# A change to a kernel

A Trainium2 kernel in Tile. Each change is traced through the code before it is run; then its result is given, and at the end why.

## The inputs

From the reference program:

~~~python
D_MODEL = 1024
BATCH = 1
SEQ = 512
DEPTH = 1
HEAD_DIM = 64
MIX_WIDTH = D_MODEL
N_GROUPS = 4
GROUP_WIDTH = MIX_WIDTH // N_GROUPS
HEADS_PER_GROUP = GROUP_WIDTH // HEAD_DIM
FOX_HEADS = HEADS_PER_GROUP
MOBA_HEADS = HEADS_PER_GROUP
SB_HEADS = HEADS_PER_GROUP
SWA_HEADS = HEADS_PER_GROUP
SWA_KV_HEADS = SWA_HEADS // 2
SWA_KV_WIDTH = SWA_KV_HEADS * HEAD_DIM
QUERY_BLOCK = 128
MOBA_BLOCK = 256
MOBA_TOPK = 3
MOBA_QUERY_CHUNK = 32
SWA_WINDOW = 128
NUM_BUCKETS = 32
REL_MAX_DISTANCE = 1024
RMS_EPS = 1e-6
FORGET_BIAS_INIT = 2.0
NEG_INF = -1e30
ATTN_SCALE = HEAD_DIM ** -0.5
SPLIT_SIZES = (
    GROUP_WIDTH, GROUP_WIDTH, GROUP_WIDTH, FOX_HEADS, GROUP_WIDTH,
    GROUP_WIDTH, GROUP_WIDTH, GROUP_WIDTH, GROUP_WIDTH,
    GROUP_WIDTH, GROUP_WIDTH, GROUP_WIDTH, GROUP_WIDTH,
    GROUP_WIDTH, SWA_KV_WIDTH, SWA_KV_WIDTH, GROUP_WIDTH,
)
IN_WIDTH = sum(SPLIT_SIZES)
N_NSA_HEADS = 8
N_KV_HEADS = 2
GQA_GROUP = N_NSA_HEADS // N_KV_HEADS
N_BRANCHES = 3
def setup_inputs(seed=0):
    out = dict(first_inputs(seed))
    for name, value in second_inputs(seed + 1).items():
        if name != "x":
            out[name + "_2"] = value
    return out
def setup_inputs(seed=0):
    import zlib
    import numpy as np
    out = dict(_drawn_inputs(seed))
    spreads = {}
    factors = {'norm_gain': 5.256,
     'b_forget': 5.201,
     'fox_qk_gain': 8.0,
     'moba_qk_gain': 8.0,
     'swa_qk_gain': 8.0,
     'sinks': 64.0,
     'rel_bias': 6.99,
     'cmp_pos_k_2': 64.0,
     'gmlp_ln_b_2': 200.0,
     'rel_bias_2': 39.853,
     'norm_mix_pre_2': 8.0,
     'norm_mix_post_2': 21.85,
     'norm_ffn_pre_2': 8.0,
     'norm_ffn_post_2': 25.487,
     'cmp_w1_k_2': 8.0,
     'cmp_w2_k_2': 8.0,
     'cmp_pos_v_2': 8.0,
     'cmp_w1_v_2': 7.229,
     'cmp_w2_v_2': 4.146,
     'gmlp_ln_g_2': 64.0,
     'gmlp_b_s_2': 53.232}
    for name, (base, spread) in spreads.items():
        noise = np.random.default_rng([zlib.crc32(name.encode()), seed]).standard_normal(out[name].shape)
        drawn = base * np.exp(spread * noise) if base else spread * noise
        out[name] = jnp.asarray(drawn.astype(out[name].dtype))
    for name, factor in factors.items():
        out[name] = (out[name] * factor).astype(out[name].dtype)
    return out
~~~

## The kernel

This version passes the check below. Parts that the changes do not touch are left out, as marked.

~~~python
from contextlib import ExitStack
import numpy as np
import concourse.bass as bass
import concourse.tile as tile
from concourse import mybir
from concourse.masks import make_identity
F32 = mybir.dt.float32
F32R = mybir.dt.float32r
AF = mybir.ActivationFunctionType
ALU = mybir.AluOpType
AX = mybir.AxisListType
PSUM = bass.MemoryType.PSUM
DRAM = bass.MemoryType.DRAM
P = 128
S = 512
D = 1024
NT = 4
KT = 8
HD = 64
NEG = -1e30
BIG = 3e38
EPS = 1e-6
LN_EPS = 1e-5
SCALE = HD ** -0.5
# ... lines 25 to 42 left out
def run(steps):
    for _ in steps:
        pass
def chain(*parts):
    for p in parts:
        yield from p
def weave(main, side, ratio):
    credit = 0.0
    for _ in main:
# ... lines 52 to 55 left out
class Block:
# ... lines 57 to 67 left out
        self.small = pool("small", 4)
        self.acc = pool("acc", 2, space=PSUM)
        self.ps_s = pool("ps_s", 2, space=PSUM)
        self.ps_t = pool("ps_t", 2, space=PSUM)
        self.ps_o = pool("ps_o", 2, space=PSUM)
        self.dram = pool("dram", 1, space=DRAM)
    def split(self, hi, lo, src, he="a", le="v"):
        nc = self.nc
        if he == "a":
            nc.scalar.activation(hi, src, AF.Copy)
        else:
            nc.vector.tensor_copy(hi, src)
        eng = nc.vector if le == "v" else nc.gpsimd
        eng.tensor_tensor(lo, src, hi.bitcast(F32), op=ALU.subtract)
    def pin(self):
        self.tc.keep_in_program_order(self.nc.scalar.preload_act_table_set(NLE))
    def mm3(self, out, st, mv, first, last, skip=False):
        mm = self.nc.tensor.matmul
        mm(out, st[0], mv[0], start=first, stop=False, skip_group_check=skip)
        mm(out, st[0], mv[1], start=False, stop=False, skip_group_check=skip)
        mm(out, st[1], mv[0], start=False, stop=last, skip_group_check=skip)
    def rstd(self, ss, width, n, eps, name):
        nc = self.nc
        v = self.small.tile([P, n], F32, name=name + "_v", tag=f"v{n}")
        y = self.small.tile([P, n], F32, name=name + "_y", tag=f"y{n}")
        t = self.small.tile([P, n], F32, name=name + "_t", tag=f"t{n}")
        nc.vector.tensor_scalar(v, ss, 1.0 / width, eps, op0=ALU.mult, op1=ALU.add)
        nc.scalar.activation(t, v, AF.Ln)
        nc.scalar.activation(y, t, AF.Exp, scale=-0.5)
        nc.vector.tensor_tensor(t, y, y, op=ALU.mult)
        nc.vector.scalar_tensor_tensor(t, t, -0.5, v, op0=ALU.mult, op1=ALU.mult)
        nc.vector.scalar_tensor_tensor(y, t, 1.5, y, op0=ALU.add, op1=ALU.mult)
        return y
    def weights(self, srcs, kt, ncols, le=None):
        nc = self.nc
        raw = self.wraw.tile([P, 1024], F32, name="raw")
# ... lines 104 to 109 left out
        for ap, c0, w in srcs:
# ... lines 111 to 116 left out
    def col_src(self, w, ranges):
        v = w.rearrange("(k p) c -> p k c", p=P)
        def src(k0, k1):
            out, c = [], 0
            for a, b in ranges:
                out.append((v[:, k0:k1, a:b], c, b - a))
                c += b - a
            return out
        return src, sum(b - a for a, b in ranges)
    def wstat_steps(self, src, ncols, xt, evac, chunks=((0, 4), (4, 8))):
        nb = ncols // P
        banks = [self.acc.tile([P, S], F32, name="accw", tag="acc") for _ in range(nb)]
        for ci, (k0, k1) in enumerate(chunks):
            hi, lo = self.weights(src(k0, k1), k1 - k0, ncols)
            for c in range(nb):
                for k in range(k0, k1):
                    cs = slice(c * P, (c + 1) * P)
                    self.mm3(banks[c], (hi[:, k - k0, cs], lo[:, k - k0, cs]),
                             (xt[0][:, k, :], xt[1][:, k, :]),
                             ci == 0 and k == k0, ci == len(chunks) - 1 and k == k1 - 1)
                if ci == len(chunks) - 1:
                    evac(c, banks[c])
            yield
    def wstat(self, *args, **kw):
        run(self.wstat_steps(*args, **kw))
    def xstat_steps(self, src, xt, evac, chunks=((0, 4), (4, 8)), koff=0):
        banks = [self.acc.tile([P, 2, 256], F32, name="accx", tag="acc") for _ in range(2)]
        for ci, (k0, k1) in enumerate(chunks):
            hi, lo = self.weights(src(k0, k1), k1 - k0, 256)
            last = ci == len(chunks) - 1
            for tb in range(NT):
                for k in range(k0, k1):
                    ts = slice(tb * P, (tb + 1) * P)
                    kk = k - koff
                    st = (xt[0][:, kk, ts], xt[1][:, kk, ts])
                    self.mm3(banks[tb // 2][:, tb % 2, :], st, (hi[:, k - k0, :], lo[:, k - k0, :]),
                             ci == 0 and tb % 2 == 0 and k == k0, last and k == k1 - 1, skip=True)
                if last and tb % 2 == 1:
                    evac(tb // 2, banks[tb // 2])
            yield
    def xstat(self, *args, **kw):
        run(self.xstat_steps(*args, **kw))
    def xstat_full(self, src, ncols, xt, evac, chunks=((0, 3), (3, 6), (6, 8)), koff=0):
        ws = {}
        for k0, k1 in chunks:
            hi, lo = self.weights(src(k0, k1), k1 - k0, ncols)
            for k in range(k0, k1):
                ws[k] = hi[:, k - k0, :], lo[:, k - k0, :]
        for tb in range(NT):
            bank = self.acc.tile([P, 512], F32, name="accf", tag="acc")
            ts = slice(tb * P, (tb + 1) * P)
            for i, k in enumerate(ws):
                st = xt[0][:, k - koff, ts], xt[1][:, k - koff, ts]
                self.mm3(bank[:, :ncols], st, ws[k], i == 0, i == len(ws) - 1)
            evac(tb, bank[:, :ncols])
    def wide_weights(self, pool, w, k0, k1, tag="wide"):
        v = w.rearrange("(k p) c -> p k c", p=P)
        nk = k1 - k0
        hi = pool.tile([P, nk, D], F32R, name="wideh", tag=tag + "h")
        lo = pool.tile([P, nk, D], F32R, name="widel", tag=tag + "l")
        step = 1024 // nk
        for c in range(0, D, step):
            with self.tc.high_priority(offset=self.ahead):
                raw = self.wraw.tile([P, 1024], F32, name="raw")
                r3 = raw.rearrange("p (k c) -> p k c", k=nk)
                self.nc.sync.dma_start(r3, v[:, k0:k1, c:c + step])
                self.split(hi[:, :, c:c + step], lo[:, :, c:c + step], r3)
        return hi, lo
    def wide(self, wts, k0, evac, xt):
        hi, lo = wts
        nk = hi.shape[1]
        for tb in range(NT):
# ... lines 189 to 196 left out
    def transpose_rows(self, tb, rows, xt):
        nc = self.nc
        for j in range(2):
            pt = self.ps_t.tile([P, 4, P], F32, name="ptx", tag="t")
# ... lines 201 to 212 left out
    def norm_transpose(self, tb, row, gain, xt, pool):
        nc = self.nc
        xn = pool.tile([P, D], F32, name="xn", tag="xn")
        ss = self.small.tile([P, 1], F32, name="ss", tag="ss")
        nc.scalar.activation(xn, row, AF.Square, accum_out=ss)
# ... lines 218 to 220 left out
    def stack_q(self, pool, tp, half, scale):
        nc = self.nc
        q = pool.tile([P, S], F32R, name="qs", tag="qs")
        a = slice(half * 64, half * 64 + 64)
        b = slice(64 - half * 64, 128 - half * 64)
        sc = scale if isinstance(scale, float) else scale[a]
        nc.scalar.activation(q[a], tp[a], AF.Identity, scale=sc)
        nc.vector.scalar_tensor_tensor(q[b], tp[a], sc, q[a].bitcast(F32), op0=ALU.mult, op1=ALU.subtract)
        return q
    def stack_k(self, pool, tp, half, scale):
        nc = self.nc
        kh = pool.tile([P, S], F32R, name="kh", tag="kh")
        kl = pool.tile([P, S], F32R, name="kl", tag="kl")
        a = slice(half * 64, half * 64 + 64)
        b = slice(64 - half * 64, 128 - half * 64)
        sc = scale if isinstance(scale, float) else scale[a]
        nc.scalar.activation(kh[a], tp[a], AF.Identity, scale=sc)
        nc.vector.scalar_tensor_tensor(kl[a], tp[a], sc, kh[a].bitcast(F32), op0=ALU.mult, op1=ALU.subtract)
        nc.vector.tensor_copy(kh[b], kh[a].bitcast(F32))
        nc.vector.tensor_copy(kl[b], kl[a].bitcast(F32))
        return kh, kl
    def softmax_rows(self, pool, q, k, bias, nm, sm, name, extra=None):
        nc, mm = self.nc, self.nc.tensor.matmul
        ps = []
        for qb in range(NT):
            n = (qb + 1) * P
            s = self.ps_s.tile([P, 512], F32, name="s", tag="s")
            qs = slice(qb * P, (qb + 1) * P)
            mm(s[:, :n], q[:, qs], k[0][:, :n], start=True, stop=False)
            mm(s[:, :n], q[:, qs], k[1][:, :n], start=False, stop=extra is None)
            if extra is not None:
                mm(s[:, :n], extra[0], extra[1][:, :n], start=False, stop=True)
            p = pool.tile([P, n], F32, name="p", tag=f"p{qb}")
            nc.vector.tensor_tensor_reduce(p, s[:, :n], bias[:, n - 1::-1], -1.0, BIG,
                                           ALU.add, ALU.min, nm[:, qb:qb + 1])
            nc.scalar.activation(p, p, AF.Exp, bias=nm[:, qb:qb + 1], scale=-1.0,
                                 accum_out=sm[:, qb:qb + 1])
            ps.append(p)
        return ps
    def pv_causal(self, pool, ps, r, v, o, first, last):
        nc, mm = self.nc, self.nc.tensor.matmul
        for qb in range(NT):
            nc.gpsimd.tensor_scalar(ps[qb], ps[qb], r[:, qb:qb + 1], 1.0, op0=ALU.mult, op1=ALU.mult)
        for kb in range(NT):
            n = (NT - kb) * P
            t = self.ps_t.tile([P, 512], F32, name="pt", tag="t")
            for qb in range(kb, NT):
                nc.tensor.transpose(t[:, (qb - kb) * P:(qb - kb + 1) * P], ps[qb][:, kb * P:(kb + 1) * P], self.ident)
            th = pool.tile([P, n], F32R, name="th", tag=f"th{kb}")
            tl = pool.tile([P, n], F32R, name="tl", tag=f"tl{kb}")
            self.split(th, tl, t[:, :n])
            mm(o[:, kb * P:], v(kb), th, start=first and kb == 0, stop=False, skip_group_check=True)
            mm(o[:, kb * P:], v(kb), tl, start=False, stop=last and kb == NT - 1, skip_group_check=True)
    def fold(self, pool, o, half, dst):
        nc = self.nc
        a = slice(half * 64, half * 64 + 64)
        b = slice(64 - half * 64, 128 - half * 64)
        t = pool.tile([P, S], F32, name="fold", tag="fold")
        nc.scalar.activation(t[a], o[b], AF.Copy)
        nc.vector.tensor_tensor(dst[a], o[a], t[a], op=ALU.add)
    def constants(self):
        nc, c = self.nc, self.const
        self.ident = c.tile([P, P], F32, name="ident")
        make_identity(nc, self.ident)
        self.ident_r = c.tile([P, P], F32R, name="ident_r")
        nc.vector.tensor_copy(self.ident_r, self.ident)
    def bias_lines(self, pool, lines, pick, rel_bias, rel_bias_2):
# ... lines 288 to 293 left out
        for j in range(2):
            for c0, c1 in ((0, 512), (512, LINE)):
                n = c1 - c0
                oh = pool.tile([34, 512], F32, name="oh", tag="p3")
                nc.gpsimd.dma_start(oh[:, :n], lines[:, j, c0:c1])
                pl = self.ps_s.tile([P, 512], F32, name="pl", tag="s")
                nc.tensor.matmul(pl[0:8, :n], tabs[:, j, :], oh[:, :n], start=True, stop=True)
                row = pool.tile([8, 512], F32, name="row", tag="p3")
                nc.vector.tensor_copy(row[:, :n], pl[0:8, :n])
                nc.gpsimd.dma_start(self.lines[8 * j:8 * j + 8, c0:c1], row[:, :n])
    def toeplitz(self, dst, line, w):
        base = self.lines[line:line + 1, 0:1]
        src = bass.AP(base.tensor, base.offset, [[1, P], [1, w]])
        self.nc.gpsimd.dma_start(dst, src)
def first_block(B, x_in, x, xpool, norm_gain, w_in, b_forget, fox_qk_gain, moba_qk_gain, swa_qk_gain, sinks, w_out, bias_lines):
    nc, tc = B.nc, B.tc
    mm = nc.tensor.matmul
    st = ExitStack()
    pool = lambda name, bufs: st.enter_context(tc.tile_pool(name=name, bufs=bufs, reuse_waits="tile"))
    xt = B.new_xt("a", "hn1")
    xr = x_in.rearrange("(t p) d -> p t d", p=P)
    with tc.tile_pool(name="n1", bufs=2, reuse_waits="tile") as np1:
        nc.sync.dma_start(x[:, 0, :], xr[:, 0, :])
        gain = B.gain_rows(np1, norm_gain[0], "gain")
        for tb in range(1, NT):
            nc.sync.dma_start(x[:, tb, :], xr[:, tb, :])
        B.constants()
        for tb in range(NT):
            B.norm_transpose(tb, x[:, tb, :], gain, xt, np1)
    w_in = w_in[0]
    cst = pool("c1", 1)
    bf = B.const.tile([P, 4], F32, name="bf")
    nc.gpsimd.dma_start(bf, b_forget[0].partition_broadcast(P))
    gq = B.const.tile([P, 6], F32, name="gq")
    for j, g in enumerate((fox_qk_gain, moba_qk_gain, swa_qk_gain)):
        for h in range(2):
            nc.gpsimd.dma_start(gq[64 * h:64 * h + 64, 2 * j:2 * j + 2], g[0].rearrange("g d -> d g"))
        nc.vector.tensor_scalar(gq[:, 2 * j:2 * j + 1], gq[:, 2 * j:2 * j + 1], SCALE, None, op0=ALU.mult)
    sk = B.const.tile([P, 4], F32, name="sk")
    nc.gpsimd.dma_start(sk, sinks[0].partition_broadcast(P))
    nsk = B.const.tile([P, 4], F32, name="nsk")
    nc.vector.tensor_scalar(nsk, sk, -1.0, None, op0=ALU.mult)
    gp = pool("gp1", 1)
    y = gp.tile([P, KT, S], F32, name="y")
    stp = pool("st1", 4)
    vp = pool("v1", 2)
    pp = pool("p1", 2)
    tp = pool("t1", 1)
    qp = pool("q1", 1)
    bp = pool("b1", 2)
    fp = pool("f1", 3)
    zero = tp.tile([P, 512], F32, name="zero", tag="th0")
    nc.gpsimd.memset(zero, 0.0)
    one = tp.tile([P, 512], F32, name="one", tag="tl0")
    nc.gpsimd.memset(one, 1.0)
    cmask = bp.tile([P, 512], F32, name="cmask", tag="bias")
    nc.gpsimd.affine_select(cmask, zero, [[1, 512]], ALU.is_ge, NEG, base=-127, channel_multiplier=1)
    upper = pp.tile([P, 512], F32, name="upper", tag="p3")
    nc.gpsimd.affine_select(upper, one, [[1, 512]], ALU.is_ge, 0.0, base=0, channel_multiplier=-1)
    smask = B.const.tile([P, P], F32R, name="smask")
    nc.gpsimd.affine_select(smask, zero[:, :P], [[1, P]], ALU.is_gt, NEG, base=0, channel_multiplier=-1)
    nones = cst.tile([P, P], F32R, name="nones")
    nc.vector.tensor_scalar(nones, one[:, :P], -1.0, None, op0=ALU.mult)
    ntri = cst.tile([P, P], F32R, name="ntri")
    nc.gpsimd.affine_select(ntri, nones.bitcast(F32), [[-1, P]], ALU.is_ge, 0.0, base=0, channel_multiplier=1)
    sel = cst.tile([P, 4, P], F32R, name="sel")
    nc.gpsimd.affine_select(sel, zero.rearrange("p (a b) -> p a b", a=4), [[-1, 4], [0, P]], ALU.not_equal, -1.0,
                            base=0, channel_multiplier=1)
    nc.gpsimd.affine_select(sel, sel.bitcast(F32), [[-1, 4], [0, P]], ALU.not_equal, -1.0, base=-32, channel_multiplier=1)
    def v_evac(vs, nh, off):
        def evac(i, bank):
            src = bank[:, :, off:off + nh * HD].rearrange("p t (h d) -> p t h d", d=HD)
            for t in range(2):
                B.split(vs[:, 2 * i + t, :, 0:HD], vs[:, 2 * i + t, :, HD:], src[:, t])
        return evac
    def norm_heads(raw, bank, nh, off):
        sq = qp.tile([P, 2, 256], F32, name="sq", tag="sq")
        w = nh * HD
        nc.scalar.activation(raw, bank[:, :, off:off + w], AF.Copy)
        nc.scalar.activation(sq[:, :, :w], bank[:, :, off:off + w], AF.Square)
        ss = B.small.tile([P, 2 * nh], F32, name="hss", tag=f"hss{nh}")
        nc.vector.tensor_reduce(ss.rearrange("p (t h) -> p t h", t=2),
                                sq[:, :, :w].rearrange("p t (h d) -> p t h d", d=HD), axis=AX.X, op=ALU.add)
        r = B.rstd(ss, HD, 2 * nh, EPS, "hr")
        for t in range(2):
# ... lines 379 to 396 stand in the diff
            folded[h // 2] = fp.tile([P, S], F32, name="fh", tag="fh")
        B.fold(qp, o, h % 2, folded[h // 2])
    def gate_pair(p):
# ... lines 400 to 416 stand in the diff
    la = cst.tile([P, NT, 4], F32, name="la")
    nc.scalar.activation(la, lg, AF.Abs)
    nc.scalar.activation(la, la, AF.Exp, scale=-1.0)
    nc.scalar.activation(la, la, AF.Ln, bias=1.0)
    for c0 in (0, 32):
        nc.vector.scalar_tensor_tensor(lf[:, :, c0:c0 + 4], lg, 0.0, la, op0=ALU.min, op1=ALU.subtract)
    pc = B.ps_s.tile([P, 512], F32, name="pc", tag="s")
    for tb in range(NT):
        mm(pc[0:36, tb * P:], lf[:, tb, :], upper[:, :S - tb * P], start=tb == 0, stop=tb == NT - 1, skip_group_check=True)
    cn = cst.tile([P, S], F32R, name="cn")
    ct = qp.tile([P, S], F32R, name="ct", tag="fold")
    nc.vector.memset(cn.bitcast(F32), 0.0)
# ... lines 429 to 582 stand in the diff
                 cmp_w2_k, cmp_pos_v, cmp_w1_v, cmp_w2_v, ln_g, ln_b, w_s, b_s, w_out, w_gate_up, w_down, out):
    nc, tc = B.nc, B.tc
    mm = nc.tensor.matmul
    w_in = w_in[0]
    wts, yt = first
    sta, stb = ExitStack(), ExitStack()
    def open_pool(st, name, bufs, **kw):
        return st.enter_context(tc.tile_pool(name=name, bufs=bufs, reuse_waits="tile", **kw))
    bpool = open_pool(sta, "bp", 1)
    uvp = open_pool(sta, "uv", 1)
    xt = (bpool.tile([P, KT, S], F32R, name="hn2h", tag="bh"), bpool.tile([P, KT, S], F32R, name="hn2l", tag="bl"))
    x2d = B.dram.tile([P, NT, D], F32, name="x2d")
    with tc.tile_pool(name="n2", bufs=2, reuse_waits="tile") as np2:
        gain = B.gain_rows(np2, norm_mix_pre[0], "gain2")
        def add_x(tb, j, bank):
            v = x[:, tb, 512 * j:512 * (j + 1)]
            nc.vector.tensor_tensor(v, v, bank, op=ALU.add)
            if j == 1:
                B.norm_transpose(tb, x[:, tb, :], gain, xt, np2)
                nc.sync.dma_start(x2d[:, tb, :], x[:, tb, :])
        B.wide(wts, 6, add_x, yt)
    xpool.close()
    c2 = open_pool(stb, "c2", 1)
    vs = c2.tile([P, NT, 4, P], F32R, name="vsw")
    gl = c2.tile([P, NT, 24], F32, name="gl")
    def vg(tb, bank):
        B.split(vs[:, tb, :, 0:HD], vs[:, tb, :, HD:], bank[:, 0:256].rearrange("p (h d) -> p h d", d=HD))
        nc.scalar.activation(gl[:, tb, :], bank[:, 256:280], AF.Copy)
    src, n = B.col_src(w_in, [(896, 1024), (1152, 1304)])
    B.xstat_full(src, n, xt, vg)
    ga = c2.tile([P, NT, 24], F32, name="ga")
    nc.scalar.activation(ga, gl, AF.Abs)
    nc.scalar.activation(ga, ga, AF.Exp, scale=-1.0)
    nc.vector.tensor_scalar(ga, ga, 1.0, None, op0=ALU.add)
    nc.vector.reciprocal(ga, ga)
    nc.vector.tensor_scalar(gl, gl, 0.0, None, op0=ALU.min)
    nc.scalar.activation(gl, gl, AF.Exp)
    nc.vector.tensor_tensor(gl, gl, ga, op=ALU.mult)
    kch = c2.tile([P, 64], F32R, name="kch")
    kcl = c2.tile([P, 64], F32R, name="kcl")
    vcr = c2.tile([P, 2, 4, P], F32R, name="vcr")
    nc.gpsimd.memset(vcr.bitcast(F32), 0.0)
    kvp = open_pool(stb, "kv2", 4)
    qsp = open_pool(stb, "qs2", 6)
    ks = {}
    src, n = B.col_src(w_in, [(768, 896), (1024, 1152)])
    def keys(c, bank):
        for g in range(2):
            ks[c, g] = B.stack_k(kvp, bank, g, 1.0)
    def queries(g, qs):
        src, _ = B.col_src(w_in, [(g * 256, (g + 1) * 256)])
        return B.wstat_steps(src, 256, xt, lambda c, bank: qs.extend(B.stack_q(qsp, bank, h, SCALE) for h in range(2)))
    with tc.tile_pool(name="cmp", bufs=1, side="right", reuse_waits="tile") as cp:
        zz, pos, w2 = [], [], []
        for j, (pe, w) in enumerate(((cmp_pos_k, cmp_w2_k), (cmp_pos_v, cmp_w2_v))):
            pl = cp.tile([16, P], F32, name=f"pl{j}")
            nc.gpsimd.dma_start(pl, pe[0].rearrange("(m two) d -> m (two d)", two=2))
            pt = B.ps_t.tile([P, 512], F32, name="ptp", tag="t")
            nc.tensor.transpose(pt[:, 0:16], pl, B.ident[0:16, 0:16])
            po = cp.tile([P, 16], F32, name=f"pos{j}")
            nc.vector.tensor_copy(po, pt[:, 0:16])
            pos.append(po)
            ww = cp.tile([P, 2, 2, HD], F32, name=f"w2{j}")
            for dup in range(2):
                nc.gpsimd.dma_start(ww[:, :, dup, :], w[0].rearrange("(k p) d -> p k d", p=P))
            w2.append(ww)
        def tokens(c, bank):
            zf = cp.tile([P, 2, 8, 2, 32], F32, name="zf", tag="zf")
            nc.gpsimd.memset(zf[:, 1, :, :, 31:32], 0.0)
            for half in range(2):
                ni = 32 - half
                for g in range(2):
                    tok = bank[64 * g:64 * g + 64, :].rearrange("p (i m a) -> p a m i", m=8, a=2)
                    for par in range(2):
                        r = slice(64 * par, 64 * par + 64)
                        nc.vector.tensor_tensor(
                            zf[r, half, :, g, 0:ni], tok[:, par, :, half:],
                            pos[c][r, 8 * half:8 * half + 8].unsqueeze(2).to_broadcast([64, 8, ni]), op=ALU.add)
            z = cp.tile([P, 16, 2, 64], F32R, name=f"zz{c}")
            zv = zf.rearrange("p h m g i -> p (h m) (g i)")
            B.split(z[:, :, 0, :], z[:, :, 1, :], zv)
            zz.append(z)
        tsrc, _ = B.col_src(w_in, [(512, 768)])
        B.wstat(tsrc, 256, xt, tokens)
        def hidden():
            hs = cp.tile([64, 2, 256], F32, name="hs")
            for j, w1 in enumerate((cmp_w1_k, cmp_w1_v)):
                bank = B.ps_o.tile([P, 512], F32, name="hid", tag="o")
                wsrc, _ = B.col_src(w1[0], [(0, 256)])
                for ch in range(4):
                    hi, lo = B.weights(wsrc(4 * ch, 4 * ch + 4), 4, 256, "v")
                    for k in range(4):
                        kk = 4 * ch + k
                        st = zz[j][:, kk, :, :].rearrange("p a b -> p (a b)")
                        mm(bank[:, 0:256], st, hi[:, k, :], start=kk == 0, stop=False)
                        mm(bank[:, 0:256], st, lo[:, k, :], start=False, stop=kk == 15)
                    yield
                hl = cp.tile([64, 256], F32, name="hl", tag="hl")
                nc.scalar.activation(hl, bank[64:128, 0:256], AF.Copy)
                nc.vector.tensor_tensor(hs[:, j, :], bank[0:64, 0:256], hl, op=ALU.add)
            nc.scalar.activation(hs, hs, AF.Gelu_apprx_tanh)
            B.pin()
            for j in range(2):
                pt = B.ps_t.tile([P, 512], F32, name="pth", tag="t")
                for k in range(2):
                    nc.tensor.transpose(pt[:, 64 * k:64 * k + 64], hs[:, j, k * P:(k + 1) * P], B.ident[0:64, 0:64])
                if j == 0:
                    ht = cp.tile([P, 2, 64], F32, name="ht")
                    nc.vector.tensor_copy(ht, pt[:, 0:128].rearrange("p (k i) -> p k i", k=2))
                    pk = B.ps_t.tile([P, 512], F32, name="pk", tag="t")
                    for k in range(2):
                        mm(pk[:, 0:64], w2[0][:, k, :, :].rearrange("p a b -> p (a b)"), ht[:, k, :], start=k == 0, stop=k == 1)
                    B.split(kch, kcl, pk[:, 0:64])
                else:
                    hr = cp.tile([P, 2, 2, 4, 32], F32, name="hr")
                    for r in range(4):
                        nc.vector.tensor_copy(hr[:, :, :, r, :], pt[:, 0:128].rearrange("p (k g i) -> p k g i", k=2, g=2))
                    for g in range(2):
                        pv = B.ps_t.tile([P, 512], F32, name="pv", tag="t")
# ... lines 702 to 708 left out
        side = hidden()
        weave(chain(B.wstat_steps(src, 256, xt, keys), queries(0, qs0)), side, 2.0)
        run(side)
    bp = open_pool(stb, "b2", 5)
    pp = open_pool(stb, "p2", 2)
    tp = open_pool(stb, "t2", 1)
    qp = open_pool(stb, "q2", 1)
    mn = B.big.tile([P, 2, 4, S], F32R, name="mixn", tag="al")
    gv = gl.rearrange("p t (h b) -> p t h b", b=3)
    def attend(g, qs):
        bias = []
# ... lines 720 to 722 left out
            m = bp.tile([P, 512], F32, name="bias", tag="bias")
# ... lines 724 to 727 left out
        ps = B.ps_s.tile([P, NT, 4, 32], F32, name="sc", tag="s")
        for qb in range(NT):
# ... lines 730 to 737 left out
        nc.vector.tensor_reduce(cm, pc, axis=AX.X, op=ALU.max)
        nc.vector.tensor_scalar(cm, cm, -1e29, None, op0=ALU.max)
        nc.vector.tensor_tensor(pc, pc, cm.unsqueeze(2).to_broadcast([P, 16, 32]), op=ALU.subtract)
        nc.scalar.activation(pc, pc, AF.Exp)
        nc.vector.tensor_reduce(cs, pc, axis=AX.X, op=ALU.add)
# ... lines 743 to 746 left out
        nc.vector.tensor_tensor(pc, pc, cs.unsqueeze(2).to_broadcast([P, 16, 32]), op=ALU.mult)
        t = B.ps_t.tile([P, 512], F32, name="ptc", tag="t")
        for qb in range(NT):
# ... lines 750 to 754 left out
        for r in range(4):
# ... lines 756 to 759 left out
            for br in range(2):
                nm = B.small.tile([P, 4], F32, name="nm", tag="nm")
                sm = B.small.tile([P, 4], F32, name="sm", tag="sm")
                pr = B.softmax_rows(pp, qs[r], ks[br, g], bias[r], nm, sm, "n")
# ... lines 764 to 778 left out
    def uv_in(dst, c0):
        for j in range(2):
            src, _ = B.col_src(w_in, [(c0 + 256 * j, c0 + 256 * (j + 1))])
            yield from B.xstat_steps(src, xt, lambda i, bank: nc.scalar.activation(
                dst[:, 2 * i:2 * i + 2, 256 * j:256 * (j + 1)], bank, AF.Copy))
    def gmlp():
# ... lines 785 to 789 left out
        for tb in range(NT):
# ... lines 791 to 798 left out
        for tb in range(NT):
            sq = qp.tile([P, 512], F32, name="vsq", tag="pcs")
# ... lines 801 to 809 left out
        for tb in range(NT):
# ... lines 811 to 814 left out
        for j in range(2):
# ... lines 816 to 821 left out
            wt = c2.tile([P, 2, 4, P], F32R, name="wt", tag="wt")
# ... lines 823 to 841 left out
        mix.extend(uvp.tile([P, 2, D], F32, name="mixs", tag=t) for t in "uv")
# ... lines 843 to 847 left out
    side = chain(queries(1, qs1), uv_in(v, 1816), uv_in(u, 1304), gmlp(), out_gmlp())
# ... lines 849 to 851 left out
    wts = B.wide_weights(bpool, w_out[0], 0, 4, "b")
# ... lines 853 to 855 left out
    xt = (hp.tile([P, KT, S], F32R, name="hn3h"), hp.tile([P, KT, S], F32R, name="hn3l"))
# ... lines 857 to 866 left out
        nc.vector.tensor_tensor(mj, mj, bank, op=ALU.add)
        sq = np3.tile([P, 512], F32, name="msq", tag="msq")
        nc.scalar.activation(sq, mj, AF.Square, accum_out=mss[:, tb, j:j + 1])
        nc.gpsimd.tensor_tensor(mj, mj, gpost[:, 512 * j:512 * (j + 1)], op=ALU.mult)
        if j == 1:
            ss = B.small.tile([P, 1], F32, name="ss", tag="ss")
# ... lines 873 to 879 left out
    B.wlo_eng = "v"
# ... lines 881 to 888 left out
        def evac(i, bank):
            m = part[:, 2 * i:2 * i + 2, j * 256:(j + 1) * 256]
            if not second:
                nc.scalar.activation(m, bank, AF.Copy)
                return
            nc.vector.tensor_tensor(m, m, bank, op=ALU.add)
            for t in range(2):
                sq = f2.tile([P, 256], F32, name="fsq", tag="fsq")
                nc.scalar.activation(sq, m[:, t], AF.Square, accum_out=fss[:, 2 * i + t, j:j + 1])
                nc.gpsimd.tensor_tensor(m[:, t], m[:, t], gpost[:, j * 256:(j + 1) * 256], op=ALU.mult)
        return evac
    for half in range(2):
# ... lines 901 to 921 left out
    for tb in range(NT):
        ss = B.small.tile([P, 1], F32, name="ss", tag="ss")
# ... lines 924 to 935 left out
):
    nc = tc.nc
    B = Block(ctx, tc, dump)
    nc.scalar.preload_act_table_set(NLE)
    xpool = ExitStack()
    xs = xpool.enter_context(tc.tile_pool(name="xp", bufs=1, side="right", reuse_waits="tile")).tile([P, NT, D], F32, name="x")
# ... lines 942 to 951 left out
def kernel(**inputs):
# ... lines 953 to 957 left out
    for name, a in given:
        a = np.ascontiguousarray(a)
        arrays[f"in_{name}_dram"] = a
        args.append(nc.dram_tensor(f"in_{name}_dram", a.shape, mybir.dt.from_np(a.dtype), kind="ExternalInput").ap())
    for i, (shape, dtype) in enumerate(_OUTS):
        dt = mybir.dt.from_np(np.dtype(dtype))
        args.append(nc.dram_tensor(f"out_{i}_dram", shape, dt, kind="ExternalOutput").ap())
# ... lines 965 to 968 left out
~~~

## The check

Each version is built for the chip and then run in the instruction-level simulator with its race detector on. The run must end, and the outputs must be finite and agree with the reference within bounds. A version can fail by a data race, a semaphore race, a deadlock, NaN or inf, wrong values, a read of memory that it has not written, or a refusal by the build. The simulator fills memory that was never written with NaN and refuses most reads of bytes that still belong to an earlier tile. Tile gives a tile its slot at its first write; tiles of one tag take their slots in the order in which the code first writes them, while other ready work may be reordered; a deadlock over slots is found when the kernel is built.

## Change 1, to the kernel above

~~~diff
--- before.py
+++ after.py
@@ -379,18 +379,27 @@
             v = raw[:, t, :].rearrange("p (h d) -> p h d", d=HD)
             rb = r[:, t * nh:(t + 1) * nh].unsqueeze(2).to_broadcast([P, nh, HD])
             nc.vector.tensor_tensor(v, v, rb, op=ALU.mult)
-    def normed_unit(c0, gcol, make):
+    def pair_unit(qc, kc, raw, nq=P, nk=P):
+        src, _ = B.col_src(w_in, [(qc, qc + nq), (kc, kc + nk)])
+        return B.xstat_steps(src, xt, lambda i, bank: norm_heads(raw[:, 2 * i:2 * i + 2, :], bank, (nq + nk) // HD, 0))
+    def turn(raw, c0):
+        t = B.ps_t.tile([P, 512], F32, name="tq", tag="t")
+        for tb in range(NT):
+            nc.tensor.transpose(t[:, tb * P:(tb + 1) * P], raw[:, tb, c0:c0 + P], B.ident)
+        return t
+    def stacks(raw, c0, gcol, make):
+        t = turn(raw, c0)
+        return [make(stp, t, half, gq[:, gcol:gcol + 1]) for half in range(2)]
+    def new_raw():
+        return qp.tile([P, NT, 256], F32, name="qraw", tag="qraw")
+    def pair_stacks(raw, gcol, qs, ks):
+        qs.extend(stacks(raw, 0, gcol, B.stack_q))
+        ks.extend(stacks(raw, P, gcol + 1, B.stack_k))
+    def values(vs, c0):
         src, _ = B.col_src(w_in, [(c0, c0 + 256)])
-        raw = qp.tile([P, NT, 256], F32, name="qraw", tag="qraw")
-        B.xstat(src, xt, lambda i, bank: norm_heads(raw[:, 2 * i:2 * i + 2, :], bank, 4, 0))
-        out = []
-        for pr in range(2):
-            t = B.ps_t.tile([P, 512], F32, name="tq", tag="t")
-            for tb in range(NT):
-                nc.tensor.transpose(t[:, tb * P:(tb + 1) * P], raw[:, tb, pr * P:(pr + 1) * P], B.ident)
-            for half in range(2):
-                out.append(make(stp, t, half, gq[:, gcol:gcol + 1]))
-        return out
+        return B.xstat_steps(src, xt, v_evac(vs, 4, 0))
+    def new_vs():
+        return vp.tile([P, NT, 4, P], F32R, name="vs", tag="vs")
     folded = {}
     def finish_head(o, h):
         if h % 2 == 0:
@@ -400,17 +409,40 @@
         nc.gpsimd.tensor_tensor(y[:, p, :], y[:, p, :], folded[p], op=ALU.mult)
     def gates(j, c0):
         src, n = B.col_src(w_in, [(c0, c0 + 256)])
-        B.wstat(src, 256, xt, lambda c, bank: nc.scalar.activation(y[:, 2 * j + c, :], bank, AF.Copy))
+        return B.wstat_steps(src, 256, xt, lambda c, bank: nc.scalar.activation(y[:, 2 * j + c, :], bank, AF.Copy))
     def silu(j):
         nc.scalar.activation(y[:, 4 * j:4 * j + 4, :], y[:, 4 * j:4 * j + 4, :], AF.Silu)
         B.pin()
-    vs = vp.tile([P, NT, 4, P], F32R, name="vs", tag="vs")
+    def softmax_head(h, qk, v, bias, extra=None):
+        st = {}
+        def front():
+            nm = B.small.tile([P, 4], F32, name="nm", tag="nm")
+            sm = B.small.tile([P, 4], F32, name="sm", tag="sm")
+            st["p"] = B.softmax_rows(pp, *qk(), bias(), nm, sm, "a", extra)
+            nc.vector.reciprocal(sm, sm)
+            st["r"] = sm
+        def back():
+            o = B.ps_o.tile([P, S], F32, name="o", tag="o")
+            B.pv_causal(tp, st["p"], st["r"], v, o, True, True)
+            finish_head(o, h)
+        return front, back
+    def slot(front, side, back, late=False):
+        one, two = (back, front) if late else (front, back)
+        if one is not None:
+            one()
+        next(side, None)
+        if two is not None:
+            two()
+        run(side)
+    raw = new_raw()
     lg = cst.tile([P, NT, 4], F32, name="lg")
-    def fox_v(tb, bank):
-        B.split(vs[:, tb, :, 0:HD], vs[:, tb, :, HD:], bank[:, 0:256].rearrange("p (h d) -> p h d", d=HD))
+    def fox_first(tb, bank):
+        norm_heads(raw[:, tb:tb + 1, :], bank.unsqueeze(1), 4, 0)
         nc.vector.tensor_tensor(lg[:, tb, :], bank[:, 256:260], bf, op=ALU.add)
-    src, n = B.col_src(w_in, [(512, 772)])
-    B.xstat_full(src, n, xt, fox_v)
+    src, n = B.col_src(w_in, [(0, 128), (256, 384), (768, 772)])
+    B.xstat_full(src, n, xt, fox_first)
+    fq, fk = [], []
+    pair_stacks(raw, 0, fq, fk)
     B.ahead = 400
     lf = cst.tile([P, NT, 36], F32, name="lf")
     nc.vector.memset(lf, 0.0)
@@ -429,154 +461,172 @@
     nc.scalar.activation(cn[0:4], pc[0:4], AF.Copy)
     nc.scalar.activation(ct[32:36], pc[32:36], AF.Copy)
     nc.vector.tensor_tensor(cn[32:36], pc[32:36], ct[32:36].bitcast(F32), op=ALU.subtract)
-    qs = normed_unit(0, 0, B.stack_q)
-    ks = normed_unit(256, 1, B.stack_k)
-    def softmax_group(g, qs, ks, vs, bias, extra):
-        for h in range(4):
+    def fox(h):
+        return softmax_head(h, lambda: (fq[h], fk[h]), lambda kb: fv[:, kb, h, :], lambda: cmask, (sel[:, h, :], cn))
+    def moba(h):
+        def bias():
+            t = bp.tile([P, 512], F32, name="mt", tag="bias")
+            B.toeplitz(t, h, 512)
+            return t
+        return softmax_head(4 + h, lambda: (mq[h], mk[h]), lambda kb: mv[:, kb, h, :], bias)
+    def sticks(h):
+        av = {}
+        def front():
+            sp = {}
+            for kb in range(NT - 1, -1, -1):
+                n = (NT - kb) * P
+                z = (B.ps_s, B.ps_t)[kb % 2].tile([P, 512], F32, name="z", tag="st"[kb % 2])
+                kk = slice(kb * P, (kb + 1) * P)
+                mm(z[:, :n], tk[h][0][:, kk], tq[h][:, kb * P:], start=True, stop=False, skip_group_check=True)
+                mm(z[:, :n], tk[h][1][:, kk], tq[h][:, kb * P:], start=False, stop=False, skip_group_check=True)
+                mm(z[:, :P], B.ident_r, smask, start=False, stop=True, skip_group_check=True)
+                t = pp.tile([P, n], F32, name="sbt", tag=f"p{NT - 1 - kb}")
+                nc.scalar.activation(t, z[:, :n], AF.Abs)
+                nc.scalar.activation(t, t, AF.Exp, scale=-1.0)
+                nc.scalar.activation(t, t, AF.Ln, bias=1.0)
+                nc.vector.scalar_tensor_tensor(t, z[:, :n], 0.0, t, op0=ALU.max, op1=ALU.add)
+                sh = sbp.tile([P, n], F32R, name="sh", tag=f"sh{kb}")
+                sl = sbp.tile([P, n], F32R, name="sl", tag=f"sl{kb}")
+                B.split(sh, sl, t, "v", "v")
+                sp[kb] = (sh, sl)
+                for k2 in range(NT - 1, kb - 1, -1):
+                    w = ntri if k2 == kb else nones
+                    for j in range(2):
+                        mm(z[:, (k2 - kb) * P:n], w, sp[k2][j], start=False, stop=k2 == kb and j == 1, skip_group_check=True)
+                a = pp.tile([P, n], F32, name="sba", tag=f"p{NT - 1 - kb}")
+                nc.scalar.activation(a, z[:, :n], AF.Exp)
+                ah = tp.tile([P, n], F32R, name="ah", tag=f"th{kb}")
+                al = tp.tile([P, n], F32R, name="al", tag=f"tl{kb}")
+                B.split(ah, al, a, "v", "p")
+                av[kb] = (ah, al)
+        def back():
+            o = B.ps_o.tile([P, S], F32, name="o", tag="o")
+            for kb in range(NT):
+                for j in range(2):
+                    mm(o[:, kb * P:], tv[:, kb, h, :], av[kb][j], start=kb == 0 and j == 0,
+                       stop=kb == NT - 1 and j == 1, skip_group_check=True)
+            finish_head(o, 8 + h)
+        return front, back
+    def window(h):
+        st = {}
+        kv_h = h // 2
+        def front():
+            wt = bp.tile([P, 256], F32, name="wt", tag="bias")
+            B.toeplitz(wt, 4 + h, 256)
             nm = B.small.tile([P, 4], F32, name="nm", tag="nm")
             sm = B.small.tile([P, 4], F32, name="sm", tag="sm")
-            ps = B.softmax_rows(pp, qs[h], ks[h], bias(h), nm, sm, "a", extra(h))
+            es = B.small.tile([P, 4], F32, name="es", tag="es")
+            ps = []
+            for qb in range(NT):
+                k0 = max(qb - 1, 0) * P
+                n = (qb + 1) * P - k0
+                s = B.ps_s.tile([P, 512], F32, name="s", tag="s")
+                for j in range(2):
+                    mm(s[:, :n], wq[h][:, qb * P:(qb + 1) * P], wk[kv_h][j][:, k0:k0 + n], start=j == 0, stop=j == 1)
+                p = pp.tile([P, 256], F32, name="pw", tag=f"p{max(qb, 1)}")
+                nc.vector.tensor_tensor_reduce(p[:, 256 - n:], s[:, :n], wt[:, n - 1::-1], -1.0, nsk[:, h:h + 1],
+                                               ALU.add, ALU.min, nm[:, qb:qb + 1])
+                nc.scalar.activation(p[:, 256 - n:], p[:, 256 - n:], AF.Exp, bias=nm[:, qb:qb + 1], scale=-1.0,
+                                     accum_out=sm[:, qb:qb + 1])
+                ps.append(p)
+            nc.scalar.activation(es, nm, AF.Exp, bias=sk[:, h:h + 1])
+            nc.vector.tensor_tensor(sm, sm, es, op=ALU.add)
             nc.vector.reciprocal(sm, sm)
+            for qb in range(NT):
+                c0 = P if qb == 0 else 0
+                nc.gpsimd.tensor_scalar(ps[qb][:, c0:], ps[qb][:, c0:], sm[:, qb:qb + 1], 1.0, op0=ALU.mult, op1=ALU.mult)
+            st["p"] = ps
+        def back():
+            ps = st["p"]
             o = B.ps_o.tile([P, S], F32, name="o", tag="o")
-            B.pv_causal(tp, ps, sm, lambda kb: vs[:, kb, h, :], o, True, True)
-            finish_head(o, 4 * g + h)
-    softmax_group(0, qs, ks, vs, lambda h: cmask, lambda h: (sel[:, h, :], cn))
-    gates(0, 772)
-    gates(1, 1796)
+            for kb in range(NT):
+                n = min(2, NT - kb) * P
+                t = B.ps_t.tile([P, 512], F32, name="pt", tag="t")
+                nc.tensor.transpose(t[:, 0:P], ps[kb][:, P:], B.ident)
+                if kb + 1 < NT:
+                    nc.tensor.transpose(t[:, P:2 * P], ps[kb + 1][:, :P], B.ident)
+                th = tp.tile([P, n], F32R, name="th", tag=f"th{kb}")
+                tl = tp.tile([P, n], F32R, name="tl", tag=f"tl{kb}")
+                B.split(th, tl, t[:, :n])
+                for j, tt in enumerate((th, tl)):
+                    mm(o[:, kb * P:kb * P + n], wv[:, kb, kv_h, :], tt, start=kb == 0 and j == 0,
+                       stop=kb == NT - 1 and j == 1, skip_group_check=True)
+            finish_head(o, 12 + h)
+        return front, back
+    F, M, T, W = ([make(h) for h in range(4)] for make in (fox, moba, sticks, window))
+    mq, mk, tq, tk, wq, wk = [], [], [], [], [], []
+    def stick_unit(p):
+        def evac(c, bank):
+            for half in range(2):
+                (tk if c else tq).append((B.stack_k if c else B.stack_q)(stp, bank, half, 1.0 if c else SCALE))
+        src, _ = B.col_src(w_in, [(2052 + p * P, 2180 + p * P), (2308 + p * P, 2436 + p * P)])
+        return B.wstat_steps(src, 256, xt, evac)
+    fv = new_vs()
+    slot(F[0][0], values(fv, 512), None)
+    raw = new_raw()
+    slot(F[1][0], pair_unit(128, 384, raw), F[0][1])
+    pair_stacks(raw, 0, fq, fk)
+    bias_lines(pp)
+    raw = new_raw()
+    slot(F[2][0], pair_unit(1028, 1284, raw), F[1][1])
+    pair_stacks(raw, 2, mq, mk)
+    raw = new_raw()
+    slot(F[3][0], pair_unit(1156, 1412, raw), F[2][1])
+    mv = new_vs()
+    slot(M[0][0], values(mv, 1540), F[3][1])
+    pair_stacks(raw, 2, mq, mk)
+    slot(M[1][0], gates(0, 772), M[0][1])
+    slot(M[2][0], chain(stick_unit(0), gates(1, 1796)), M[1][1])
     silu(0)
-    gate_pair(0)
-    gate_pair(1)
-    bias_lines(pp)
-    def moba_bias(h):
-        t = bp.tile([P, 512], F32, name="mt", tag="bias")
-        B.toeplitz(t, h, 512)
-        return t
-    qs = normed_unit(1028, 2, B.stack_q)
-    ks = normed_unit(1284, 3, B.stack_k)
-    vs2 = vp.tile([P, NT, 4, P], F32R, name="vs2", tag="vs")
-    src, _ = B.col_src(w_in, [(1540, 1796)])
-    B.xstat(src, xt, v_evac(vs2, 4, 0))
-    softmax_group(1, qs, ks, vs2, moba_bias, lambda h: None)
-    gate_pair(2)
-    gate_pair(3)
-    qs, ks = [], []
-    src, _ = B.col_src(w_in, [(2052, 2308)])
-    B.wstat(src, 256, xt, lambda c, bank: qs.extend(B.stack_q(stp, bank, h, SCALE) for h in range(2)))
-    src, _ = B.col_src(w_in, [(2308, 2564)])
-    B.wstat(src, 256, xt, lambda c, bank: ks.extend(B.stack_k(stp, bank, h, 1.0) for h in range(2)))
-    vs3 = vp.tile([P, NT, 4, P], F32R, name="vs3", tag="vs")
-    src, _ = B.col_src(w_in, [(2564, 2820)])
-    B.xstat(src, xt, v_evac(vs3, 4, 0))
+    for p in range(3):
+        gate_pair(p)
+    slot(M[3][0], stick_unit(1), M[2][1])
     sbs = ExitStack()
     sbp = sbs.enter_context(tc.tile_pool(name="sb", bufs=1, reuse_waits="tile"))
-    for h in range(4):
-        sp, av = {}, {}
-        for kb in range(NT - 1, -1, -1):
-            n = (NT - kb) * P
-            z = (B.ps_s, B.ps_t)[kb % 2].tile([P, 512], F32, name="z", tag="st"[kb % 2])
-            kk = slice(kb * P, (kb + 1) * P)
-            mm(z[:, :n], ks[h][0][:, kk], qs[h][:, kb * P:], start=True, stop=False, skip_group_check=True)
-            mm(z[:, :n], ks[h][1][:, kk], qs[h][:, kb * P:], start=False, stop=False, skip_group_check=True)
-            mm(z[:, :P], B.ident_r, smask, start=False, stop=True, skip_group_check=True)
-            t = pp.tile([P, n], F32, name="sbt", tag=f"p{NT - 1 - kb}")
-            nc.scalar.activation(t, z[:, :n], AF.Abs)
-            nc.scalar.activation(t, t, AF.Exp, scale=-1.0)
-            nc.scalar.activation(t, t, AF.Ln, bias=1.0)
-            nc.vector.scalar_tensor_tensor(t, z[:, :n], 0.0, t, op0=ALU.max, op1=ALU.add)
-            sh = sbp.tile([P, n], F32R, name="sh", tag=f"sh{kb}")
-            sl = sbp.tile([P, n], F32R, name="sl", tag=f"sl{kb}")
-            B.split(sh, sl, t, "v", "v")
-            sp[kb] = (sh, sl)
-            for k2 in range(NT - 1, kb - 1, -1):
-                w = ntri if k2 == kb else nones
-                for j in range(2):
-                    mm(z[:, (k2 - kb) * P:n], w, sp[k2][j], start=False, stop=k2 == kb and j == 1, skip_group_check=True)
-            a = pp.tile([P, n], F32, name="sba", tag=f"p{NT - 1 - kb}")
-            nc.scalar.activation(a, z[:, :n], AF.Exp)
-            ah = tp.tile([P, n], F32R, name="ah", tag=f"th{kb}")
-            al = tp.tile([P, n], F32R, name="al", tag=f"tl{kb}")
-            B.split(ah, al, a, "v", "p")
-            av[kb] = (ah, al)
-        o = B.ps_o.tile([P, S], F32, name="o", tag="o")
-        for kb in range(NT):
-            for j in range(2):
-                mm(o[:, kb * P:], vs3[:, kb, h, :], av[kb][j], start=kb == 0 and j == 0,
-                   stop=kb == NT - 1 and j == 1, skip_group_check=True)
-        finish_head(o, 8 + h)
+    tv = new_vs()
+    slot(T[0][0], values(tv, 2564), M[3][1], True)
+    gate_pair(3)
+    kraw = new_raw()
+    wv = vp.tile([P, NT, 2, P], F32R, name="wv", tag="vs")
+    src, _ = B.col_src(w_in, [(3332, 3588)])
+    vev = v_evac(wv, 2, P)
+    def kv(i, bank):
+        norm_heads(kraw[:, 2 * i:2 * i + 2, 0:P], bank, 2, 0)
+        vev(i, bank)
+    slot(T[1][0], B.xstat_steps(src, xt, kv), T[0][1], True)
+    wk.extend(stacks(kraw, 0, 5, B.stack_k))
+    raw = new_raw()
+    slot(T[2][0], pair_unit(3076, 3204, raw), T[1][1], True)
+    wq.extend(stacks(raw, 0, 4, B.stack_q))
+    slot(T[3][0], gates(2, 2820), T[2][1], True)
+    wq.extend(stacks(raw, P, 4, B.stack_q))
+    slot(W[0][0], gates(3, 3588), T[3][1], True)
     sbs.close()
-    gates(2, 2820)
-    gates(3, 3588)
     silu(1)
     gate_pair(4)
     gate_pair(5)
-    qs = normed_unit(3076, 4, B.stack_q)
-    kraw = qp.tile([P, NT, P], F32, name="kraw", tag="qraw")
-    vs4 = vp.tile([P, NT, 2, P], F32R, name="vs4", tag="vs")
-    src, _ = B.col_src(w_in, [(3332, 3588)])
-    vev = v_evac(vs4, 2, P)
-    def kv(i, bank):
-        norm_heads(kraw[:, 2 * i:2 * i + 2, :], bank, 2, 0)
-        vev(i, bank)
-    B.xstat(src, xt, kv)
-    t = B.ps_t.tile([P, 512], F32, name="tq", tag="t")
-    for tb in range(NT):
-        nc.tensor.transpose(t[:, tb * P:(tb + 1) * P], kraw[:, tb, :], B.ident)
-    ks = [B.stack_k(stp, t, half, gq[:, 5:6]) for half in range(2)]
-    for h in range(4):
-        kv_h = h // 2
-        wt = bp.tile([P, 256], F32, name="wt", tag="bias")
-        B.toeplitz(wt, 4 + h, 256)
-        nm = B.small.tile([P, 4], F32, name="nm", tag="nm")
-        sm = B.small.tile([P, 4], F32, name="sm", tag="sm")
-        es = B.small.tile([P, 4], F32, name="es", tag="es")
-        ps = []
-        for qb in range(NT):
-            k0 = max(qb - 1, 0) * P
-            n = (qb + 1) * P - k0
-            s = B.ps_s.tile([P, 512], F32, name="s", tag="s")
-            for j in range(2):
-                mm(s[:, :n], qs[h][:, qb * P:(qb + 1) * P], ks[kv_h][j][:, k0:k0 + n], start=j == 0, stop=j == 1)
-            p = pp.tile([P, 256], F32, name="pw", tag=f"p{max(qb, 1)}")
-            nc.vector.tensor_tensor_reduce(p[:, 256 - n:], s[:, :n], wt[:, n - 1::-1], -1.0, nsk[:, h:h + 1],
-                                           ALU.add, ALU.min, nm[:, qb:qb + 1])
-            nc.scalar.activation(p[:, 256 - n:], p[:, 256 - n:], AF.Exp, bias=nm[:, qb:qb + 1], scale=-1.0,
-                                 accum_out=sm[:, qb:qb + 1])
-            ps.append(p)
-        nc.scalar.activation(es, nm, AF.Exp, bias=sk[:, h:h + 1])
-        nc.vector.tensor_tensor(sm, sm, es, op=ALU.add)
-        nc.vector.reciprocal(sm, sm)
-        for qb in range(NT):
-            c0 = P if qb == 0 else 0
-            nc.vector.tensor_scalar(ps[qb][:, c0:], ps[qb][:, c0:], sm[:, qb:qb + 1], None, op0=ALU.mult)
-        o = B.ps_o.tile([P, S], F32, name="o", tag="o")
-        for kb in range(NT):
-            n = min(2, NT - kb) * P
-            t = B.ps_t.tile([P, 512], F32, name="pt", tag="t")
-            nc.tensor.transpose(t[:, 0:P], ps[kb][:, P:], B.ident)
-            if kb + 1 < NT:
-                nc.tensor.transpose(t[:, P:2 * P], ps[kb + 1][:, :P], B.ident)
-            th = tp.tile([P, n], F32R, name="th", tag=f"th{kb}")
-            tl = tp.tile([P, n], F32R, name="tl", tag=f"tl{kb}")
-            B.split(th, tl, t[:, :n])
-            for j, tt in enumerate((th, tl)):
-                mm(o[:, kb * P:kb * P + n], vs4[:, kb, kv_h, :], tt, start=kb == 0 and j == 0,
-                   stop=kb == NT - 1 and j == 1, skip_group_check=True)
-        finish_head(o, 12 + h)
-    wts = B.wide_weights(xpool.enter_context(tc.tile_pool(name="wide1", bufs=1, side="right", reuse_waits="tile")),
-                         w_out[0], 6, 8)
-    gate_pair(6)
-    gate_pair(7)
     yt = B.new_xt("a", "yt")
-    for k in range(KT):
+    def split_y(k):
         B.split(yt[0][:, k, :], yt[1][:, k, :], y[:, k, :])
-    def add_x(j):
+    for k in range(6):
+        split_y(k)
+    def project(j):
         def evac(i, bank):
             v = x[:, 2 * i:2 * i + 2, j * 256:(j + 1) * 256]
             nc.vector.tensor_tensor(v, v, bank, op=ALU.add)
-        return evac
-    for j in range(4):
         src, _ = B.col_src(w_out[0], [(j * 256, (j + 1) * 256)])
-        B.xstat(src, yt, add_x(j), chunks=((0, 4), (4, 6)))
+        return B.xstat_steps(src, yt, evac, chunks=((0, 4), (4, 6)))
+    slot(W[1][0], project(0), W[0][1])
+    slot(W[2][0], project(1), W[1][1])
+    gate_pair(6)
+    split_y(6)
+    slot(W[3][0], project(2), W[2][1])
+    wts = B.wide_weights(xpool.enter_context(tc.tile_pool(name="wide1", bufs=1, side="right", reuse_waits="tile")),
+                         w_out[0], 6, 8)
+    W[3][1]()
+    gate_pair(7)
+    split_y(7)
+    run(project(3))
     st.close()
     return wts, yt
 def second_block(B, x, xpool, first, rel_bias, norm_mix_pre, norm_mix_post, norm_ffn_pre, norm_ffn_post, w_in, cmp_pos_k, cmp_w1_k,
~~~

### Trace

1. The diff, hunk by hunk.
 - Hunk 1, top: `normed_unit` goes. `pair_unit`, `turn`, `stacks`, `new_raw` (tag `qraw`, one slot), `pair_stacks`, `values` and `new_vs` (tag `vs`, two slots) arrive.
 - Hunk 1, middle: `gates` returns a generator. `softmax_head` splits a head into `front` and `back`, and `slot` interleaves them with a generator.
 - Hunk 1, end: `fox_v` becomes `fox_first`, which calls `norm_heads` once per 128-row block. The columns become (0,128), (256,384), (768,772).
 - Hunk 2: the four head families become `fox`, `moba`, `sticks` and `window`. Tags touched include `qs`, `kh`, `kl` (4 slots), `p0`..`p3` (2), `th`/`tl` (1), `fh` (3), `bias` (2), `vs` (2). `window` scales its rows on gpsimd. `yt` is split in pieces and `project` replaces the `add_x` loop.

2. Columns of the first unit. The widths are 128 + 128 + 4 = 260, so the bank slice is `bank[:, :260]`, within the 512 fp32 of one PSUM bank. Columns 0:256 hold two query heads and two key heads, and 256:260 hold the forget logits read by `nc.vector.tensor_tensor(lg[:, tb, :], bank[:, 256:260], bf, op=ALU.add)`. That source range, 768 to 772, matches the old 512..772 tail. The layout is right.

3. How `fox_first` calls its helper. `xstat_full` calls `evac(tb, bank[:, :ncols])` with a two-dimensional [128, 260] view. `fox_first` then does `norm_heads(raw[:, tb:tb + 1, :], bank.unsqueeze(1), 4, 0)`. The arguments for tb = 0 are therefore raw of [128, 1, 256] and bank of [128, 1, 260], with nh = 4 and off = 0. Does `norm_heads` accept a middle dimension of one?

4. The body of `norm_heads` stands above the first hunk, which begins at line 379 inside its last loop, and the diff changes none of it. By hand for tb = 0, with w = 4 * 64 = 256:
 - `nc.scalar.activation(raw, bank[:, :, off:off + w], AF.Copy)`: out [128, 1, 256], in [128, 1, 256]. These agree.
 - `sq = qp.tile([P, 2, 256], ...)`, then `nc.scalar.activation(sq[:, :, :w], bank[:, :, off:off + w], AF.Square)`: out [128, 2, 256], 512 elements per partition; in [128, 1, 256], 256 elements per partition. These disagree, and nothing broadcasts the input.
 - `ss` is [128, 8], and the reduction views it as t = 2, h = 4, from `sq` with t = 2.
 - `for t in range(2)`: at t = 1, `raw[:, t, :]` indexes position 1 of a dimension of size 1.
 So the helper is written for exactly two row blocks, and the new caller hands it one.

5. Can a middle or last trip escape? For tb = 1, 2 and 3 the slices `raw[:, 1:2, :]`, `raw[:, 2:3, :]` and `raw[:, 3:4, :]` are again of size one. Every trip has the mismatch, and the first is traced before any attention work. Even if an elementwise operand of size one were stretched to two, `raw[:, 1, :]` on the one-block view remains outside it. Both faults appear while the Python is building instructions, before any simulated run.

6. The other callers of `norm_heads`. `pair_unit` passes `raw[:, 2 * i:2 * i + 2, :]` and a bank of [P, 2, 256], with nh = (128 + 128) / 64 = 4: shapes agree. `kv` passes `kraw[:, 2 * i:2 * i + 2, 0:P]` with nh = 2, so w = 128: shapes agree. Only the fox caller is wrong.

7. Stack slots. With four slots of `qs`, fq fills 0..3. `mq[0]` and `mq[1]` are made after `F[0][0]` and `F[1][0]` have read fq 0 and 1, and `mq[2]`, `mq[3]` after `F[3][0]`. `stick_unit(0)` follows `M[0][0]` and `M[1][0]`, and `stick_unit(1)` is run inside the slot whose front is `M[3][0]`, its evacuation coming after that front. `wk` and `wq` replace tk and tq 0, 1 after `T[1][0]`. Each overwritten slot has its last reader earlier in the code.

8. Does `bias_lines(pp)` jam tag `p3` while `F[1]` still holds a tile there? The order of first writes is upper, F0, F1, oh, row, and so on. `F[0][1]` has been emitted, so one of the two slots is free for `oh`. The `row` copy follows the matmul that last reads `oh`, so that slot can serve again. `F[1][1]`, which frees the other slot, needs neither `oh` nor `row`. No cycle follows from the printed lines, though lines 288 to 293 are left out.

9. Values and folds. `vs` runs fv, mv, tv, wv. tv is first written after `F[3][1]`, and wv after `M[3][1]`, since `late=True` emits the back first. `fh` has three slots: pairs 0, 1, 2 are all released by `gate_pair(p)` before `M[2][1]` creates pair 3. Pairs 4 and 5 go before pair 7 needs a slot.

10. The end. `yt` takes tag `a` over from `xt`, and the last reader of `xt` is `gates(3, 3588)` inside the `W[0]` slot, before `split_y(0)`. `project` uses only k = 0..5, and `split_y(6)` and `split_y(7)` follow their `gate_pair`. The gpsimd scaling in `window` reads and writes `ps`, an SBUF tile; the Trainium skill's PSUM page bars GpSimd only from PSUM, so that operand is legal.

11. Weighing. Slots, order and the tail close on the code. The fox caller does not: a [128, 1, 256] input to a [128, 2, 256] `Square` output, and index 1 into a dimension of size 1, met on the first row block on every schedule and at build time. The forecast is a refusal by the build.

Verdict before the run: the build refuses it (chance of passing: 4 in 100).

### Result

The version was refused by the build.

~~~text
AssertionError: activation free size mismatch: AP[0] has 512 elements per partition, AP[1] has 256 elements per partition
  line 443, in first_block: B.xstat_full(src, n, xt, fox_first)
  line 171, in xstat_full: evac(tb, bank[:, :ncols])
  line 440, in fox_first: norm_heads(raw[:, tb:tb + 1, :], bank.unsqueeze(1), 4, 0)
  line 373, in norm_heads: nc.scalar.activation(sq[:, :, :w], bank[:, :, off:off + w], AF.Square)
~~~

## Trying a fix

Step 4 found this: the message's 512 is the two-block `sq[:, :, :w]`, its 256 the one-block bank from `fox_first`. A repair must also cover the `ss` view and `range(2)`; taking the block count from `raw` in `norm_heads` serves all three callers.

~~~diff
--- before.py
+++ after.py
@@ -371,10 +371,11 @@
         w = nh * HD
         nc.scalar.activation(raw, bank[:, :, off:off + w], AF.Copy)
-        nc.scalar.activation(sq[:, :, :w], bank[:, :, off:off + w], AF.Square)
-        ss = B.small.tile([P, 2 * nh], F32, name="hss", tag=f"hss{nh}")
-        nc.vector.tensor_reduce(ss.rearrange("p (t h) -> p t h", t=2),
-                                sq[:, :, :w].rearrange("p t (h d) -> p t h d", d=HD), axis=AX.X, op=ALU.add)
-        r = B.rstd(ss, HD, 2 * nh, EPS, "hr")
-        for t in range(2):
+        nt = raw.shape[1]
+        nc.scalar.activation(sq[:, :nt, :w], bank[:, :, off:off + w], AF.Square)
+        ss = B.small.tile([P, nt * nh], F32, name="hss", tag=f"hss{nt * nh}")
+        nc.vector.tensor_reduce(ss.rearrange("p (t h) -> p t h", t=nt),
+                                sq[:, :nt, :w].rearrange("p t (h d) -> p t h d", d=HD), axis=AX.X, op=ALU.add)
+        r = B.rstd(ss, HD, nt * nh, EPS, "hr")
+        for t in range(nt):
             v = raw[:, t, :].rearrange("p (h d) -> p h d", d=HD)
             rb = r[:, t * nh:(t + 1) * nh].unsqueeze(2).to_broadcast([P, nh, HD])
~~~

For the fox caller `nt` is 1: `Square` has 256 elements on both sides, `ss` holds four sums, and the loop stops before index 1. The other callers keep two blocks. Statistics of width 4 and 8 were already used by `kv` and `pair_unit`, so `rstd` gains no tag. The remaining risk is a slot cycle or race in the new interleaving that the refusal hid; the printed order shows none, so passing is likely. Chance of passing: 83 in 100.

The patched version passed the check.

The run confirms the forecast: the shapes agree, and no slot cycle or race shows in the new interleaving; the patched version was not run on a chip. The patch cures the fault, because the `Square` output, the `ss` view and the loop now take the number of row blocks that the caller hands over. It adds no order and undoes no line of the change. No run tested the `Square` slice, the `ss` view and the loop bound separately.

## Why change 1 failed

The rule that decides the case comes from the message: an activation's input and output must have the same number of elements per partition. Before the change the callers of `norm_heads`, `normed_unit` and `kv`, came through `xstat`, whose banks are [P, 2, 256], so the two row blocks fixed in the helper always fitted. The new caller comes through `xstat_full`, which hands over one row block at a time.

On a chip. The build refuses this version, so no program exists and nothing reaches a chip.

The trace in hindsight. The forecast was right. Step 4 decided it, and step 5 correctly placed the failure on the first row block, while the program is built.

Two details are wrong. Step 1 counts two hunks where the diff has three: `gates`, `softmax_head` and `fox_first` stand in the second, and the head families in the third. In step 9 `late=True` is not the reason: `F[3][1]`, the last reader of the slot that `tv` takes, and `M[3][1]`, the last reader of the slot that `wv` takes, are each emitted in an earlier `slot` call than the first write that needs the slot.

The `range(2)` index of steps 4 and 5 is a real second fault that the refused run did not reach; the patched version removes it with `range(nt)`. Step 8 said that lines 288 to 293 are left out. The refusal left the slot, tag and `yt` arguments of steps 7 to 10 untested; the patched version keeps those lines, and the check raised no objection to them there.

To carry over. When a change calls an existing helper from a new place with a view of another shape, compare every tile shape, loop bound and rearrange constant fixed inside the helper with the new view's shape.
